# A change to a kernel

A Trainium2 kernel in raw Bass for eight cores. Each change is traced through the code before it is run; then its result is given, and at the end why.

## The inputs

From the reference program:

~~~python
D_MODEL = 1024
BATCH = 16
SEQ = 2048
DEPTH = 2
EPS = 1e-6
POOL_WINDOWS = (2, 4, 8, 16)
POOL_GROUPS = 4
POOL_DH = D_MODEL // 8
POOL_WIDTH = POOL_GROUPS * POOL_DH
CONV_WIDTH = D_MODEL // 2
CONV_K = 3
AB_IN = POOL_WIDTH + 3 * CONV_WIDTH
AB_OUT = POOL_WIDTH + CONV_WIDTH
SGU_CHUNK = 128
SGU_GROUPS = 4
SGU_DH = D_MODEL // 8
SGU_WIDTH = SGU_GROUPS * SGU_DH
SB_HEADS = 8
SB_DH = 64
SB_WIDTH = SB_HEADS * SB_DH
SB_BLOCK = 128
CD_IN = 2 * SGU_WIDTH + 3 * SB_WIDTH
CD_OUT = SGU_WIDTH + SB_WIDTH
D_FF = 4 * D_MODEL
N_AB = (DEPTH + 1) // 2
N_CD = DEPTH // 2
kernel_name = 'hybrid_pool_conv_sgu_stickbreak_trunk'
def setup_inputs(seed: int = 0) -> dict:
    key = jax.random.key(seed)
    ks = jax.random.split(key, 20)
    nrm = jax.random.normal
    f32 = jnp.float32
    res_scale = 1.0 / math.sqrt(2 * DEPTH)
    return {
        'x': nrm(ks[0], (BATCH, SEQ, D_MODEL), f32),
        'mix_norm_g': 1.0 + 0.01 * nrm(ks[1], (DEPTH, D_MODEL), f32),
        'mlp_norm_g': 1.0 + 0.01 * nrm(ks[2], (DEPTH, D_MODEL), f32),
        'ab_w_in': nrm(ks[3], (N_AB, D_MODEL, AB_IN), f32) * D_MODEL ** -0.5,
        'pool_w': nrm(ks[4], (N_AB, POOL_GROUPS, POOL_DH, POOL_DH), f32) * POOL_DH ** -0.5,
        'pool_scale': 1.0 + 0.02 * nrm(ks[5], (N_AB, POOL_GROUPS, POOL_DH), f32),
        'conv_w': nrm(ks[6], (N_AB, CONV_K, CONV_WIDTH), f32) * CONV_K ** -0.5,
        'conv_b': 0.01 * nrm(ks[7], (N_AB, CONV_WIDTH), f32),
        'ab_w_out': nrm(ks[8], (N_AB, AB_OUT, D_MODEL), f32) * AB_OUT ** -0.5 * res_scale,
        'cd_w_in': nrm(ks[9], (N_CD, D_MODEL, CD_IN), f32) * D_MODEL ** -0.5,
        'sgu_norm_g': 1.0 + 0.01 * nrm(ks[10], (N_CD, SGU_WIDTH), f32),
        'sgu_norm_b': 0.01 * nrm(ks[11], (N_CD, SGU_WIDTH), f32),
        'sgu_w': nrm(ks[12], (N_CD, SGU_GROUPS, SGU_CHUNK, SGU_CHUNK), f32) * SGU_CHUNK ** -0.5,
        'sgu_b': 1.0 + 0.01 * nrm(ks[13], (N_CD, SGU_GROUPS, SGU_CHUNK), f32),
        'cd_w_out': nrm(ks[14], (N_CD, CD_OUT, D_MODEL), f32) * CD_OUT ** -0.5 * res_scale,
        'mlp_w1': nrm(ks[15], (DEPTH, D_MODEL, D_FF), f32) * D_MODEL ** -0.5,
        'mlp_w2': nrm(ks[16], (DEPTH, D_FF, D_MODEL), f32) * D_FF ** -0.5 * res_scale,
        'final_norm_g': 1.0 + 0.01 * nrm(ks[17], (D_MODEL,), f32),
    }
~~~

## The kernel

This version passes the check below. Parts that the changes do not touch are left out, as marked.

~~~python
import contextlib
import numpy as np
import concourse.bass as bass
import concourse.mybir as mybir
from concourse.bass_utils import run_bass_kernel_spmd
F32 = mybir.dt.float32
BF16 = mybir.dt.bfloat16
AF = mybir.ActivationFunctionType
ALU = mybir.AluOpType
NCORES = 8
SEQ = 2048
D = 1024
NSEQ = 2
EPS = 1e-6
NEG = -30000.0
# ... lines 16 to 25 stand in the diff
VB = 0.0
GB = 0.0
SB = 0.0
TB = 0.0
WB = 10.0
HB = 0.0
# ... lines 32 to 35 left out
BANKS = {"g": (0, 1, 2, 3), "z": (4, 5), "pv": (6,), "n": (7,), "pool": (4, 5), "u": (0, 1, 2, 3), "d": (0, 1, 2, 3)}
# ... lines 37 to 63 left out
class T:
    __slots__ = ("w", "rs")
    def __init__(self):
        self.w = None
        self.rs = []
class Op:
    __slots__ = ("eng", "fn", "deps", "dma", "dur", "lat", "nbytes", "idx", "late", "start", "end",
                 "sig", "chan", "val", "val2", "vc", "waits", "succ", "npend", "ready", "aset", "boost", "tight")
# ... lines 72 to 81 left out
class Sched:
# ... lines 83 to 93 left out
    def op(self, eng, fn, rd=(), wr=(), dur=0.1, dma=None, nbytes=0, lat=0.0, aset=None, boost=0.0):
        o = Op()
        o.boost = boost
        o.tight = False
        o.eng = eng
        o.fn = fn
        o.dma = dma
        o.dur = dur
        o.lat = lat
        o.nbytes = nbytes
        o.aset = aset
        o.idx = len(self.ops)
        o.sig = dma is not None
        deps = {}
        for t in rd:
            if t.w is not None:
                deps[t.w] = 1
        for t in wr:
            if t.w is not None:
                deps[t.w] = 1
            for r in t.rs:
                deps[r] = 1
        o.deps = list(deps)
        for t in rd:
            t.rs.append(o)
        for t in wr:
            t.w = o
            t.rs = []
        self.ops.append(o)
        return o
# ... lines 124 to 173 left out
        aset = None
# ... lines 175 to 220 left out
    def place_waits(self):
# ... lines 222 to 225 left out
        for o in self.seq:
# ... lines 227 to 249 left out
            o.waits = list(best.values())
# ... lines 251 to 261 left out
    def prepare(self, nc, st, finals):
# ... lines 263 to 268 left out
        def run(name, eng):
            for o in self.by[name]:
# ... lines 271 to 274 left out
                if o.dma is not None:
                    ins.then_inc(dsem[o.dma], 16)
                elif o.sig:
                    ins.then_inc(esem[name], 1)
# ... lines 279 to 287 left out
        self.rs = []
class GOp:
    __slots__ = ("eng", "fn", "waits", "dma", "chan", "val", "sig", "vc", "idx", "val2")
class GSched:
# ... lines 292 to 304 left out
    def op(self, eng, fn, reads=(), writes=(), dma_key=None):
# ... lines 306 to 308 left out
        o.dma = dma_key is not None
        o.sig = o.dma
# ... lines 311 to 335 left out
        o.waits = list(best.values())
# ... lines 337 to 344 left out
        vc = dict(cur)
        vc[o.chan] = o.val
        o.vc = vc
# ... lines 348 to 354 left out
    def prepare(self, st, final_waits=()):
# ... lines 356 to 371 left out
        def run(engname, eng):
            for o in self.ops[engname]:
# ... lines 374 to 377 left out
                if o.sig:
                    if o.dma:
                        ins.then_inc(dsem[o.chan[1]], 16)
                    else:
                        ins.then_inc(esem[engname], 1)
# ... lines 383 to 394 left out
def _prep_weights(inp):
    blocks = []
# ... lines 397 to 438 left out
    cf = np.concatenate([
        gv, rc.reshape(128, 64),
        np.tile(inp["sgu_norm_g"][0].reshape(1, 512), (128, 1)),
        np.tile(inp["sgu_norm_b"][0].reshape(1, 512), (128, 1)),
        np.tile(inp["sgu_b"][0].reshape(1, 512), (128, 1)),
        np.full((128, 512), -0.5, np.float32),
    ], axis=1).astype(np.float32)
    j = np.arange(128)[:, None]
    k = np.arange(128)[None, :]
    ones = np.ones((128, 128), np.float32)
# ... lines 449 to 453 left out
    cb = np.concatenate([ones, ident, nui, nones, negm, poolw], axis=1).astype(np.float32)
# ... lines 455 to 458 left out
def _prep_new(inp):
    def col(v, n):
        return v.reshape(n, 128).T
    cf = np.zeros((128, 144), np.float32)
# ... lines 463 to 465 left out
    cf[:, 40:44] = inp["pool_scale"][0].T
    cf[:, 44:56] = inp["conv_w"][0].reshape(3, 4, 128).transpose(2, 0, 1).reshape(128, 12)
    cf[:, 56:60] = col(inp["conv_b"][0], 4)
    cf[:, 60] = EPS
    cf[:, 61:65] = col(inp["sgu_norm_g"][0], 4)
    cf[:, 65:69] = col(inp["sgu_norm_b"][0], 4)
    cf[:, 69] = -0.5
# ... lines 473 to 484 stand in the diff
        self.nseq = NSEQ
        self.nc = nc
        self.S = GSched(nc)
        self.xT, self.wblk, self.wmov, self.cf_d, self.cb_d, self.sg_d, self.oT = dram
        self.ps = ps
# ... lines 490 to 496 left out
    def sb(self, name, shape, dt, off=None):
# ... lines 498 to 500 left out
        nbytes = n * (4 if dt == F32 else 2)
        nbytes = (nbytes + 31) // 32 * 32
# ... lines 503 to 511 left out
        self.hT, _ = self.sb("hT", [128, 8, SEQ], F32)
        self.xn, _ = self.sb("xn", [128, 8, SEQ], BF16)
        self.mix, _ = self.sb("mix", [128, 8, SEQ], BF16)
        self.wring, _ = self.sb("wring", [128, GRING, 1024], BF16)
        self.cf, _ = self.sb("cfs", [128, 2176], F32)
        self.cb, _ = self.sb("cbs", [128, 1152], BF16)
        self.wmt, _ = self.sb("wmt", [128, 512], BF16)
        self.ms, _ = self.sb("ms", [128, 2, 512], F32)
# ... lines 520 to 534 left out
        self.pb, o = self.sb("pb", [128, SEQ], BF16, off=o)
# ... lines 536 to 538 left out
        self.rt = []
# ... lines 540 to 555 left out
        self.st6, o = self.sb("st6", [128, 4, 8], F32, off=o)
# ... lines 557 to 613 left out
        keep = self.scr_groups[self.scr_cur] if self.scr_cur is not None else []
        self.S.alias([t for t in cur if t not in keep], old)
        self.scr_cur = grp
    def bank(self):
        i = self.bank_rr
        self.bank_rr = (self.bank_rr + 1) % 8
        return i
# ... lines 621 to 660 left out
        S = self.S
# ... lines 662 to 676 left out
        S = self.S
        hT, ms, cf = self.hT, self.ms, self.cf
        sq = self.mix[:, 0:2, :].rearrange("p a (b n) -> p (a b) n", n=512)
        L_sq = [self.L_mix[c][t] for c in range(2) for t in range(4)]
        ones = self.cb[:, 0:128]
# ... lines 682 to 723 left out
    def mlp(self, l):
        S = self.S
        self.rmsnorm(8 + 16 * l)
        self.use_scratch("rt")
        rr = [0]
        for q in range(4):
            for j in range(8):
                def evac(t, bi, j=j):
                    ts = slice(t * 512, (t + 1) * 512)
                    r = rr[0] % 3
                    rr[0] += 1
                    S.op("act", lambda e: e.activation(out=self.rt[r][:], in_=self.bank_ap(bi), func=AF.Relu),
                         reads=[self.L_bank[bi]], writes=[self.L_rt[r]])
                    S.op("act", lambda e: e.activation(out=self.mix[:, j, ts], in_=self.rt[r][:], func=AF.Square),
                         reads=[self.L_rt[r]], writes=[self.L_mix[j][t]])
                self.proj_fm(self.xn, self.L_xn, evac)
            for c in range(8):
                def evac2(t, bi, c=c):
                    ts = slice(t * 512, (t + 1) * 512)
                    S.op("dve", lambda e: e.tensor_tensor(out=self.hT[:, c, ts], in0=self.bank_ap(bi),
                                                          in1=self.hT[:, c, ts], op=ALU.add),
                         reads=[self.L_bank[bi], self.L_h[c][t]], writes=[self.L_h[c][t]])
                self.proj_fm(self.mix, self.L_mix, evac2)
    def layer0(self):
        S = self.S
        cf = self.cf
# ... lines 750 to 752 left out
        T = SEQ
# ... lines 754 to 835 left out
        S = self.S
        cf = self.cf
# ... lines 838 to 911 left out
        ZB = [0, 1]
# ... lines 913 to 975 left out
    def att_item(self, a, ln, h, Tq, b, zi, avb):
        S = self.S
# ... lines 978 to 983 left out
        c0 = max(0, b - 4 * Tq) * 128
        q0 = Tq * 512 + c0
        q1 = (Tq + 1) * 512
        zb = 2 * zi + h
# ... lines 988 to 997 left out
        def zmm(pe, with_t):
# ... lines 999 to 1005 left out
            ins = None
            for i, (l, r) in enumerate(seq):
                ins = pe.matmul(out, lhsT=l, rhs=r, start=(i == 0), stop=(i == n - 1), skip_group_check=True)
            if diag:
                ins = pe.matmul(zp[:, c0:c0 + 128], lhsT=ident, rhs=negm, start=False, stop=True,
# ... lines 1011 to 1050 left out
        return self.S.prepare(st, final_waits=self.out_ops)
class Builder:
    def __init__(self, wseq=None):
        nc = self.nc = bass.Bass("TRN2", target_bir_lowering=False)
        self.S = Sched()
        self.xT = nc.dram_tensor("xT", [NSEQ, D, SEQ], F32, kind="ExternalInput").ap()
        self.wblk = nc.dram_tensor("wblk", [NBLK, 128, 1024], F32, kind="ExternalInput").ap()
        self.wmov = nc.dram_tensor("wmov", [2, 128, 4096], F32, kind="ExternalInput").ap()
        self.cf_d = nc.dram_tensor("cf", [128, 2176], F32, kind="ExternalInput").ap()
        self.cb_d = nc.dram_tensor("cb", [128, 1152], F32, kind="ExternalInput").ap()
# ... lines 1061 to 1070 stand in the diff
        self.oT = nc.dram_tensor("oT", [NSEQ, D, SEQ], F32, kind="ExternalOutput").ap()
        self.ps = [nc.alloc_psum_tensor("ps%d" % i, [128, 1024], F32) for i in range(4)]
        self.off = 16512
        self.lim = 229344
        self.recording = wseq is None
        self.wseq = [] if wseq is None else wseq
# ... lines 1077 to 1087 left out
    def sb(self, name, shape, dt, at=None):
# ... lines 1089 to 1091 left out
        nbytes = (n * (2 if dt == BF16 else 4) + 31) // 32 * 32
        if at is None:
            at = self.off
            self.off += nbytes
            assert self.off <= self.lim, (name, self.off)
        return self.nc.alloc_sbuf_tensor_at(name, list(shape), dt, offset=at), at, at + nbytes
    def alloc(self):
        nc = self.nc
        new = self.sb
        self.h = [new("h%d" % s, [128, 2, 8, 512], F32)[0] for s in range(2)]
        xn = [new("xn%d" % s, [128, 2, 8, 512], BF16) for s in range(2)]
        self.xn = [x[0] for x in xn]
        hid = [new("hid%d" % i, [128, 2, 8, 512], BF16) for i in range(2)]
        self.hid = [x[0] for x in hid]
        mx = [new("mix%d" % i, [128, 2, 8, 512], BF16) for i in range(2)]
# ... lines 1107 to 1127 stand in the diff
        self.K, _, at = new("K", [128, 4, 1024], BF16, at=at)
        self.V, _, at = new("V", [128, 8, 512], BF16, at=at)
        at = hid[0][1]
        self.XB, _, at = new("XB", [128, 1024], F32, at=at)
        self.PR, _, at = new("PR", [128, 1026], F32, at=at)
        self.Y, _, at = new("Y", [128, 1024], F32, at=at)
        self.PA, _, at = new("PA", [128, 1040], F32, at=at)
        self.X1, _, at = new("X1", [128, 1040], F32, at=at)
        self.X2, _, at = new("X2", [128, 1040], F32, at=at)
        self.pb, _, at = new("pb", [128, 1024], BF16, at=at)
        assert at <= hid[1][2]
        self.vnb = new("vnb", [128, 8, 512], BF16, at=hid[1][1])[0]
        self.sgst = new("sgst", [128, 1024], F32, at=tt_at)[0]
# ... lines 1141 to 1153 stand in the diff
        self.t_h = [[[T() for c in range(8)] for t in range(2)] for s in range(2)]
        self.t_xn = [[[T() for c in range(8)] for t in range(2)] for s in range(2)]
        self.t_hid = [[[T() for c in range(8)] for t in range(2)] for i in range(2)]
        self.t_mx = [[[T() for c in range(8)] for t in range(2)] for i in range(2)]
        self.t_ring = [T() for i in range(RING)]
        self.t_TT = [[T(), T()] for i in range(3)]
        self.t_Kh = T()
        self.t_Vh = T()
        self.t_cf, self.t_R, self.t_cb, self.t_wmt, self.t_fl, self.t_sg, self.t_ones, self.t_fm = T(), T(), T(), T(), T(), T(), T(), T()
        self.t_ms = [T(), T()]
        self.t_prh = [[T() for c in range(4)] for s in range(2)]
        self.t_pah = [[T() for c in range(4)] for s in range(2)]
        self.t_AT = [T() for i in range(NAT)]
        self.t_st6 = [T() for i in range(8)]
        self.t_K = [[T() for t in range(2)] for a in range(4)]
        self.t_V = [T() for n in range(8)]
        self.t_XB = [T(), T()]
        self.t_PR, self.t_Y, self.t_PA, self.t_X1, self.t_X2, self.t_pb = T(), T(), [T(), T(), T()], T(), T(), T()
        self.t_vnb = [T() for n in range(8)]
# ... lines 1173 to 1178 stand in the diff
    def mx_all(self, i):
        return [x for t in self.t_mx[i] for x in t]
    def xn_all(self, s):
        return [x for t in self.t_xn[s] for x in t]
    def conv_all(self):
        return self.t_XB + [self.t_PR, self.t_Y] + self.t_PA + [self.t_X1, self.t_X2, self.t_pb]
# ... lines 1185 to 1191 stand in the diff
        self.rr[kind] = i + 1
        return l[i % len(l)]
    def bap(self, i):
        return self.ps[i // 2][:, (i % 2) * 512:(i % 2) * 512 + 512]
    def size(self, key):
        return 2 if key[0] < 2 else (4 if key[2] == 0 else 3)
    def runs(self, pos, n):
        i = pos % RING
        if i + n <= RING:
            return [(i, 0, n)]
        return [(i, 0, RING - i), (0, RING - i, n)]
    def load(self, key, pos, n):
        kind, b, j = key
        S = self.S
        cast = False
        rd = []
        if kind == 2:
            src = self.wcm[b // 2][:, j * 2048:j * 2048 + n * 512]
            rd = self.t_wcm[b][j]
        elif key in self.t_wsc:
            src = self.wsc[b if kind == 0 else NBLK + 4 * b + j]
            rd = [self.t_wsc[key]]
        else:
            cast = True
            src = self.wblk[b] if kind == 0 else self.wmov[b][:, j * 1024:(j + 1) * 1024]
# ... lines 1217 to 1220 left out
        for i, a, e in self.runs(pos, n):
            w = e - a
            out = self.ring[:, i:i + w, :].rearrange("p a b -> p (a b)")
            S.op("pool", (lambda out, sr: (lambda eng: eng.dma_start(out=out, in_=sr)))(out, src[:, a * 512:e * 512]),
                 rd=rd, wr=[self.t_ring[x] for x in range(i, i + w)], dur=0.55, dma=("ring", i),
                 nbytes=w * (115000 if cast else 75000))
# ... lines 1227 to 1231 left out
    def store_ring(self, dst, i, w, t):
        src = self.ring[:, i:i + w, :].rearrange("p a b -> p (a b)")
# ... lines 1234 to 1264 left out
    def rs(self, p):
        return self.ring[:, p % RING, :]
    def rt(self, p):
        return self.t_ring[p % RING]
    def wk(self, pos, k):
        return self.ring[:, pos[k // 4] % RING, (k % 4) * 128:(k % 4) * 128 + 128]
    def mms(self, out, pairs, rd, wr, dur, skip=False):
        def fn(pe):
            ins = None
            n = len(pairs)
            for i, (l, r) in enumerate(pairs):
                ins = pe.matmul(out, lhsT=l, rhs=r, start=(i == 0), stop=(i == n - 1),
                                **({"skip_group_check": True} if skip else {}))
            return ins
        return self.S.op("pe", fn, rd=rd, wr=wr, dur=dur)
    def acc(self, out, l, r, start, stop, rd, wr, dur=0.22):
        return self.S.op("pe", lambda e: e.matmul(out, lhsT=l, rhs=r, start=start, stop=stop), rd=rd, wr=wr, dur=dur)
    def act(self, out, in_, func, rd, wr, n, aset=None, **kw):
        return self.S.op("act", lambda e: e.activation(out=out, in_=in_, func=func, **kw), rd=rd, wr=wr,
                         dur=0.17 + n * 0.00083, aset=aset)
    def tt(self, eng, out, a, b, op, rd, wr, dur):
        return self.S.op(eng, lambda e: e.tensor_tensor(out=out, in0=a, in1=b, op=op), rd=rd, wr=wr, dur=dur)
    def stt(self, out, a, sc, b, op0, op1, rd, wr, dur=0.8, eng="dve"):
        return self.S.op(eng, lambda e: e.scalar_tensor_tensor(out=out, in0=a, scalar=sc, in1=b, op0=op0, op1=op1),
                         rd=rd, wr=wr, dur=dur)
    def ts(self, eng, out, a, s1, s2, op0, op1, rd, wr, dur):
        kw = {} if op1 is None else {"op1": op1}
        return self.S.op(eng, lambda e: e.tensor_scalar(out=out, in0=a, scalar1=s1, scalar2=s2, op0=op0, **kw),
                         rd=rd, wr=wr, dur=dur)
    def cp(self, eng, out, a, rd, wr, dur):
        return self.S.op(eng, lambda e: e.tensor_copy(out=out, in_=a), rd=rd, wr=wr, dur=dur)
    def proj(self, key, src, t_src, evac, tiles=(0, 1), fine=False, hold=False, kind="g"):
# ... lines 1297 to 1313 left out
        S = self.S
# ... lines 1315 to 1358 left out
        TT, tT = self.TT, self.t_TT
# ... lines 1360 to 1420 left out
        m, tm = self.mx[0], self.t_mx[0]
        self.tsum(self.xn[s], self.t_xn[s], [m[:, 0, 0:4, :], m[:, 0, 4:8, :], m[:, 1, 0:4, :]],
                  [tm[0][0:4], [tm[0][4:6], tm[0][6:8]], [tm[1][0:2], tm[1][2:4]]])
    def up_strassen(self, s, base, q):
        X, tX = self.xn[s], self.t_xn[s]
        m, tm = self.mx[0], self.t_mx[0]
        hd, td = self.hid[q % 2], self.t_hid[q % 2]
        def group(g):
# ... lines 1429 to 1431 left out
            def prod(kind, hs, rhs, trhs, start, stop=True):
# ... lines 1433 to 1437 left out
                def fn(pe):
                    ins = None
                    for i, (l, r) in enumerate(pairs):
                        ins = pe.matmul(out, lhsT=l, rhs=r, start=start and i == 0, stop=(i == 3), skip_group_check=True)
# ... lines 1442 to 1493 left out
    def pairs(self, s, base, X, tX, eng, kind):
# ... lines 1495 to 1498 left out
        for c in range(0, 8, 2):
            steps += self.pair_std(base + c, s, c, X, tX, eng, kind)
        return [], steps
    def setup(self):
        S = self.S
        S.op("dve", lambda e: e.memset(self.ones[:], 1.0), wr=[self.t_ones], dur=0.1)
        S.op("sp", lambda e: e.dma_start(out=self.cf[:], in_=self.ncf_d), wr=[self.t_cf], dur=0.4, dma="cf", nbytes=73728,
             boost=1000.0)
        self.load_x(0, 0, (0,))
        self.load_x(0, 0, (1,), [self.t_h[0][0][5]])
        self.prefetch()
        S.op("pool", lambda e: e.dma_start(out=self.cb[:, 128:640], in_=self.ncb_d[:, 128:640]), rd=[self.t_h[0][1][5]],
# ... lines 1511 to 1519 stand in the diff
             dur=0.4, dma="bsb", nbytes=262144)
        self.tt("dve", self.wmt[:], self.sgst[:, 0:512], self.sgst[:, 512:1024], ALU.mult, [self.t_sg], [self.t_wmt], 0.7)
        S.alias([x for y in self.t_TT for x in y], [self.t_sg])
        bi = self.bank("n")
        self.mms(self.bap(bi), [(self.ones[:], self.wmt[:])], [self.t_ones, self.t_wmt], [self.t_bank[bi]], 0.3)
        ba = self.bap(bi)
        for g in range(4):
# ... lines 1527 to 1537 stand in the diff
        steps = []
        def squares(q):
            def f():
                r = range(q * 4, q * 4 + 4)
                self.act(xn[:, t, q * 4:q * 4 + 4, :], h[:, t, q * 4:q * 4 + 4, :], AF.Square,
                         [th[c] for c in r], [tx[c] for c in r], 2048)
            return f
        st = {}
        def sums():
            self.tt("dve", xn[:, t, 0:4, :], xn[:, t, 0:4, :], xn[:, t, 4:8, :], ALU.add, tx, tx[0:4], 1.22)
            self.tt("dve", xn[:, t, 0:2, :], xn[:, t, 0:2, :], xn[:, t, 2:4, :], ALU.add, tx[0:4], tx[0:2], 0.69)
            self.tt("dve", xn[:, t, 0, :], xn[:, t, 0, :], xn[:, t, 1, :], ALU.add, tx[0:2], tx[0:1], 0.43)
# ... lines 1550 to 1561 left out
        def rstd1():
# ... lines 1563 to 1571 left out
            self.act(self.ms[m][:], self.bap(bi), AF.Ln, [self.t_bank[bi], self.t_cf], [self.t_ms[m]], 512, aset="ln",
                     scale=1.0 / D, bias=self.cf[:, 60:61])
# ... lines 1574 to 1598 left out
        def square(c):
            def f():
                self.act(xn[:, t, c, :], h[:, t, c, :], AF.Square, [th[c]], [tx[c]], 512)
                if final is not None:
                    self.act(h[:, t, c, :], h[:, t, c, :], AF.Copy, [th[c], self.t_cf], [th[c]], 512,
                             scale=self.cf[:, gcol + c:gcol + c + 1])
# ... lines 1605 to 1610 left out
    def layer0_in(self, s, p, m, tiles=(0, 1), first=True, last=True):
        S = self.S
        mx, tm = self.mx[m], self.t_mx[m]
        xn, tx = self.xn[s], self.t_xn[s]
        cf = self.cf
        XB, PR, Y, PA, X1, X2, pb = self.XB, self.PR, self.Y, self.PA, self.X1, self.X2, self.pb
# ... lines 1617 to 1620 left out
        more = p == 0 or tiles[-1] == 0
# ... lines 1622 to 1737 left out
    def mlp(self, s, l, quarters=4, alone=False, mk=None):
# ... lines 1739 to 1767 left out
        def ups(q):
            b0 = base + q * 16
# ... lines 1770 to 1778 left out
        segs = [ups(0) + ups(1)]
        if alone and base in self.t_wcm:
# ... lines 1781 to 1806 left out
    def layer1_in(self, s, p):
        S = self.S
        mx, tm = self.mx[0], self.t_mx[0]
        xn, tx = self.xn[s], self.t_xn[s]
        cf = self.cf
        def mov(which, evac):
            slots = []
            def chunk(n):
                def f():
# ... lines 1816 to 1821 stand in the diff
                    pairs = [(xn[:, t, k, c0:c0 + 128], self.rs(slots[k])) for k in range(8)]
                    self.mms(self.bap(bi), pairs, [self.rt(x) for x in slots] + tx[t], [self.t_bank[bi]], MM8)
                    evac(n, bi)
                    if n == 7:
                        self.release(slots)
                return f
            return [chunk(n) for n in range(8)]
        def ev_v(n, bi):
            self.cp("dve", self.V[:, n, :], self.bap(bi), [self.t_bank[bi]], [self.t_V[n]], 0.69)
        def qk(a):
            def ev_q(t, bi):
                self.act(mx[:, t, 4 + a, :], self.bap(bi), AF.Copy, [self.t_bank[bi]], [tm[t][4 + a]], 512)
# ... lines 1834 to 1855 left out
        def gate(t, g):
            def f():
# ... lines 1858 to 1860 left out
                def fn(pe):
                    ins = None
                    for n in range(4):
                        ins = pe.matmul(ba[:, n * 128:(n + 1) * 128], lhsT=self.vnb[:, t * 4 + n, g * 128:(g + 1) * 128],
# ... lines 1865 to 1879 left out
        for a in range(4):
            steps += qk(a)
        steps += sv + [u(g) for g in range(4)]
        def last():
            for f in gates:
# ... lines 1885 to 1894 stand in the diff
        def begin():
# ... lines 1896 to 1905 stand in the diff
            def f():
                n0 = len(S.ops)
                unit1(a, t, qb)
                for o in S.ops[n0:]:
                    if o.eng == "act":
                        o.boost = SB
                    if o.eng == "dve":
                        o.boost = TB
            def unit1(a, t, qb):
                i = t * 4 + qb
                gi = p * 8 + i
# ... lines 1917 to 1973 stand in the diff
                vb = [(jj, b) for jj, b in enumerate(blocks) if b >= 0]
                def fv(pe):
                    ins = None
# ... lines 1977 to 1991 stand in the diff
            for t in range(2):
                for qb in range(4):
                    steps.append(unit(a, t, qb))
# ... lines 1995 to 2004 stand in the diff
    def weave(self, main, side, upto=1.0, after=0.0):
        total = sum(self.wgt.get(f, 1.0) for f in main)
        m = len(side)
        done = 0
        acc = 0.0
        for f in main:
            f()
            acc += self.wgt.get(f, 1.0)
            x = (acc / total - after) / (upto - after)
            want = min(m, max(0, int(m * x + 1e-9)))
            while done < want:
                side[done]()
                done += 1
        for g in side[done:]:
            g()
    def program(self):
        self.setup()
        for p in range(2):
            if p == 0:
                for f in self.norm_tile(0, 0, 0, fine=True) + self.norm_tile(0, 1, 0):
                    f()
                m0, l0 = self.layer0_in(0, 0, 0)
                self.weave(m0[:2], [])
                self.weave(m0[2:], [lambda: self.load_x(1, 0, (0, 1), [self.t_xn[0][1][7]])] + self.norm(1, 0))
            else:
                m0, l0 = self.layer0_in(0, 1, 0)
                self.weave(m0, self.norm_tile(1, 1, 32, final=0) + [lambda: self.load_x(1, 1, (1,))]
                           + self.norm_tile(1, 0, 0) + self.norm_tile(1, 1, 0))
            l0()
            m1, l1 = self.layer0_in(1, p, 1)
            self.weave(m1[:8] + self.out_proj(0, 0, 0), [])
            self.weave(m1[8:], self.norm(0, 8))
# ... lines 2037 to 2048 stand in the diff
            e1()
            m = self.mlp(0, 1)
            self.weave(sum(m[:4], []), self.attention(1, p), upto=0.75)
            self.weave(self.out_proj(1, 1, 0), [])
            self.weave(sum(m[4:], []), self.norm(1, 24), upto=0.5)
            if p == 0:
# ... lines 2055 to 2061 stand in the diff
                self.weave(d1, self.norm_tile(1, 0, 32, final=0) + [lambda: self.load_x(1, 1, (0,))])
            else:
                self.weave(d1, self.norm_tile(1, 0, 32, final=1))
        for f in self.norm_tile(1, 1, 32, final=1, fine=True):
            f()
        self.flag()
# ... lines 2068 to 2077 stand in the diff
        self.flag_op.sig = True
    def build(self):
        nc = self.nc
        S = self.S
        S.order()
        S.place_waits()
        with contextlib.ExitStack() as st:
            run, wait_for = S.prepare(nc, st, self.finals)
            gbar = st.enter_context(nc.semaphore("gbar"))
            dram = (self.xT, self.wblk, self.wmov, self.cf_d, self.cb_d, self.sg_d, self.oT)
            general = GeneralBuilder(nc, dram, self.ps).build(st)
# ... lines 2089 to 2135 left out
~~~

## The check

Each version is built for the chip and then run in the instruction-level simulator with its race detector on. The run must end, and the outputs must be finite and agree with the reference within bounds. A version can fail by a data race, a semaphore race, a deadlock, NaN or inf, wrong values, a read of memory that it has not written, or a refusal by the build. The simulator fills memory that was never written with NaN and refuses most reads of bytes that still belong to an earlier tile.

## Change 1, to the kernel above

~~~diff
--- before.py
+++ after.py
@@ -16,10 +16,13 @@
 ENGS = ("pe", "act", "dve", "pool", "sp")
 NBLK = 172
 GRING = 5
-RING = 12
+RING = 16
 NAT = 5
 OUTS = False
 MM8 = 1.735
+CTAIL = 2.0 ** -70
+OFLOOR = 2.0 ** -76
+VCEIL = 3.9
 RB = 20.0
 NB = 10.0
 ZB = 20.0
@@ -473,12 +476,12 @@
     for g, wdw in enumerate((2, 4, 8, 16)):
         cf[:, 80 + g * 16:96 + g * 16] = 1.0 / np.minimum(np.arange(16) + 1, wdw)
     bsb = np.ascontiguousarray(np.broadcast_to(inp["sgu_b"][0].reshape(1, 512), (128, 512))).astype(np.float32)
-    floor = np.zeros((128, 2, 384), np.float32)
+    floor = np.zeros((128, 2, 256), np.float32)
     q = np.arange(128)[:, None]
     k = np.arange(128)[None, :]
-    floor[:, :, 256:] = (k >= q).astype(np.float32)[:, None, :]
+    floor[:, :, 128:] = (k >= q).astype(np.float32)[:, None, :]
     cb = np.concatenate([np.ones((128, 128), np.float32), inp["pool_w"][0].transpose(1, 0, 2).reshape(128, 512),
-                         floor.reshape(128, 768)], axis=1).astype(np.float32)
+                         floor.reshape(128, 512)], axis=1).astype(np.float32)
     return dict(ncf=cf, bsb=bsb, ncb=cb)
 class GeneralBuilder:
     def __init__(self, nc, dram, ps):
@@ -1061,10 +1064,10 @@
         self.sg_d = nc.dram_tensor("sg", [128, 1024], F32, kind="ExternalInput").ap()
         self.ncf_d = nc.dram_tensor("ncf", [128, 144], F32, kind="ExternalInput").ap()
         self.bsb_d = nc.dram_tensor("bsb", [128, 512], F32, kind="ExternalInput").ap()
-        self.ncb_d = nc.dram_tensor("ncb", [128, 1408], F32, kind="ExternalInput").ap()
+        self.ncb_d = nc.dram_tensor("ncb", [128, 1152], F32, kind="ExternalInput").ap()
         self.wsc = nc.dram_tensor("wsc", [NBLK + 8, 128, 1024], BF16, kind="Internal").ap()
         self.wcm = nc.dram_tensor("wcm", [NBLK // 2, 128, 3584], BF16, kind="Internal").ap()
-        self.kvd = nc.dram_tensor("kvd", [2, 128, 2048], BF16, kind="Internal").ap()
+        self.kvd = nc.dram_tensor("kvd", [2, 128, 1024], BF16, kind="Internal").ap()
         self.t_wsc = {}
         self.t_wcm = {}
         self.t_kvd = [[T(), T()], [T(), T()]]
@@ -1107,21 +1110,24 @@
         self.mx = [x[0] for x in mx]
         self.ring = new("ring", [128, RING, 512], BF16)[0]
         self.TT, tt_at, _ = new("TT", [128, 3, 4, 512], BF16)
-        self.Kh = new("Kh", [128, 4, 256], BF16)[0]
-        self.Vh = new("Vh", [128, 2, 512], BF16)[0]
+        self.Kh = new("Kh", [128, 4, 128], BF16)[0]
+        self.Vh = new("Vh", [128, 512], BF16)[0]
         self.cf = new("cfs", [128, 144], F32)[0]
         self.R = new("R", [128, 4, 128], F32)[0]
-        self.cb = new("cbs", [128, 1408], BF16)[0]
+        self.cb = new("cbs", [128, 1152], BF16)[0]
         self.wmt = new("wmt", [128, 512], BF16)[0]
         self.ones = new("ones", [128, 128], BF16)[0]
         self.ms = [new("ms%d" % i, [128, 512], F32)[0] for i in range(2)]
-        self.flags = new("flags", [128, 208], F32)[0]
+        self.flags = new("flags", [128, 224], F32)[0]
         self.fl2 = new("fl2", [128, 8], F32)[0]
         self.fl3 = new("fl3", [128, 2], BF16)[0]
         self.fl4 = new("fl4", [128, 2], mybir.dt.int32)[0]
         self.prh = [new("prh%d" % s, [128, 4, 2], F32)[0] for s in range(2)]
         self.pah = [new("pah%d" % s, [128, 4, 16], F32)[0] for s in range(2)]
-        self.AT = [new("AT%d" % i, [128, 6, 128], BF16)[0] for i in range(NAT)]
+        self.AT = [new("AT%d" % i, [128, 4, 128], BF16)[0] for i in range(NAT)]
+        self.om = new("om", [128, 512], BF16)[0]
+        self.t_om = T()
+        self.t_vs = T()
         self.st6 = new("st6", [128, 8, 8], F32)[0]
         self.cT = [new("cT%d" % i, [128, 512], F32, at=mx[0][1] + 12288 + i * 2048)[0] for i in range(2)]
         at = mx[1][1]
@@ -1141,13 +1147,15 @@
         self.keep = [[None, None], [None, None]]
         self.C = [[None, None], [None, None]]
         self.A = [[None, None], [None, None]]
+        self.sq = [[None, None], [None, None]]
         self.stg = [[], []]
         for s in range(2):
             at = xn[s][1]
             for j in range(2):
-                self.keep[s][j], _, at = new("keep%d%d" % (s, j), [128, 768], F32, at=at)
-                self.C[s][j], _, at = new("C%d%d" % (s, j), [128, 768], F32, at=at)
-                self.A[s][j], _, at = new("A%d%d" % (s, j), [128, 768], BF16, at=at)
+                self.keep[s][j], _, at = new("keep%d%d" % (s, j), [128, 512], F32, at=at)
+                self.C[s][j], _, at = new("C%d%d" % (s, j), [128, 512], F32, at=at)
+                self.A[s][j], _, at = new("A%d%d" % (s, j), [128, 512], BF16, at=at)
+                self.sq[s][j], _, at = new("sq%d%d" % (s, j), [128, 512], BF16, at=at)
             assert at <= xn[s][2]
             for j in range(8):
                 self.stg[s].append(new("stg%d%d" % (s, j), [128, 512], F32, at=xn[s][1] + j * 2048)[0])
@@ -1173,6 +1181,7 @@
         self.t_keep = [T(), T()]
         self.t_C = [T(), T()]
         self.t_A = [T(), T()]
+        self.t_sq = [T(), T()]
         self.t_bank = [T() for i in range(8)]
     def hid_all(self, i):
         return [x for t in self.t_hid[i] for x in t]
@@ -1185,7 +1194,7 @@
     def kv_all(self):
         return [x for a in self.t_K for x in a] + self.t_V
     def att_all(self):
-        return self.t_keep + self.t_C + self.t_A
+        return self.t_keep + self.t_C + self.t_A + self.t_sq
     def bank(self, kind):
         l = BANKS[kind]
         i = self.rr.get(kind, 0)
@@ -1511,9 +1520,10 @@
              wr=[self.t_cb], dur=0.55, dma="cb", nbytes=120000)
         for i in range(NAT):
             S.op("pool", (lambda i: (lambda e: e.memset(self.AT[i][:], 0.0)))(i), wr=[self.t_AT[i]], dur=0.75)
+        S.op("dve", lambda e: e.memset(self.om[:], 1.0), wr=[self.t_om], dur=0.2)
     def setup2(self):
         S = self.S
-        S.op("pool", lambda e: e.dma_start(out=self.cb[:, 640:1408], in_=self.ncb_d[:, 640:1408]), rd=[self.t_mx[0][0][0]], wr=[self.t_fm], dur=0.55,
+        S.op("pool", lambda e: e.dma_start(out=self.cb[:, 640:1152], in_=self.ncb_d[:, 640:1152]), rd=[self.t_mx[0][0][0]], wr=[self.t_fm], dur=0.55,
              dma="fm", nbytes=170000)
         S.op("sp", lambda e: e.dma_start(out=self.sgst[:], in_=self.sg_d), rd=[self.t_mx[0][0][0]], wr=[self.t_sg], dur=0.4, dma="sg", nbytes=524288)
         S.op("sp", lambda e: e.dma_start(out=self.R[:].rearrange("p g t -> p (g t)"), in_=self.bsb_d), rd=[self.t_mx[0][0][0]], wr=[self.t_R],
@@ -1527,11 +1537,13 @@
             self.stt(self.R[:, g, :], ba[:, g * 128:(g + 1) * 128], self.cf[:, 65 + g:66 + g], self.R[:, g, :],
                      ALU.mult, ALU.add, [self.t_bank[bi], self.t_cf, self.t_R], [self.t_R], 0.35)
     def load_x(self, s, p, tiles=(0, 1), after=()):
+        w = 1 if s == 0 else 2
         for t in tiles:
-            for c in range(8):
-                src = self.xT[s, c * 128:(c + 1) * 128, p * 1024 + t * 512:p * 1024 + (t + 1) * 512]
-                self.S.op("sp", (lambda t, c, src: (lambda e: e.dma_start(out=self.h[s][:, t, c, :], in_=src)))(t, c, src),
-                          rd=list(after), wr=[self.t_h[s][t][c]], dur=0.45, dma=("h", s, t, c), nbytes=262144)
+            for c in range(0, 8, w):
+                src = self.xT[s, c * 128:(c + w) * 128, p * 1024 + t * 512:p * 1024 + (t + 1) * 512].rearrange(
+                    "(a p) n -> p a n", a=w)
+                self.S.op("sp", (lambda t, c, src: (lambda e: e.dma_start(out=self.h[s][:, t, c:c + w, :], in_=src)))(t, c, src),
+                          rd=list(after), wr=self.t_h[s][t][c:c + w], dur=0.45, dma=("h", s, t, c), nbytes=262144 * w)
     def norm_tile(self, s, t, gcol, final=None, fine=False):
         S = self.S
         h, xn, th, tx = self.h[s], self.xn[s], self.t_h[s][t], self.t_xn[s][t]
@@ -1816,6 +1828,8 @@
                     if n == 0:
                         for j in range(4):
                             slots.extend(self.take((1, which, j)))
+                        if which == 1 and s == 0 and p == 0:
+                            self.vbound(slots)
                     t = n // 4
                     c0 = (n % 4) * 128
                     bi = self.bank("g")
@@ -1885,10 +1899,27 @@
                 f()
             S.alias(self.hid_all(1), self.t_vnb)
         return steps, last
+    def vbound(self, slots):
+        S = self.S
+        TT = self.TT[:].rearrange("p a b n -> p (a b) n")
+        for k in range(8):
+            self.act(TT[:, k, :], self.rs(slots[k]), AF.Square, [self.rt(slots[k])], [self.t_TT[k // 4][k % 4 // 2]], 512)
+        bi = self.bank("n")
+        self.mms(self.bap(bi), [(self.ones[:], TT[:, k, :]) for k in range(8)],
+                 self.t_TT[0] + self.t_TT[1] + [self.t_ones], [self.t_bank[bi]], MM8)
+        f = self.fl2
+        S.op("dve", lambda e: e.tensor_reduce(out=f[:, 2:3], in_=self.bap(bi), axis=mybir.AxisListType.X, op=ALU.max),
+             rd=[self.t_bank[bi]], wr=[self.t_vs], dur=0.7)
+        g = self.cf[:, 16:24]
+        g2 = self.st6[:, 0, :]
+        self.tt("dve", g2, g, g, ALU.mult, [self.t_cf], [self.t_st6[0]], 0.1)
+        S.op("dve", lambda e: e.tensor_reduce(out=f[:, 3:4], in_=g2, axis=mybir.AxisListType.X, op=ALU.max),
+             rd=[self.t_st6[0]], wr=[self.t_vs], dur=0.1)
+        self.tt("dve", f[:, 2:3], f[:, 2:3], f[:, 3:4], ALU.mult, [self.t_vs], [self.t_vs], 0.1)
     def attention(self, s, p):
         S = self.S
         mx, tm = self.mx[0], self.t_mx[0]
-        floor = self.cb[:, 640:1408]
+        floor = self.cb[:, 640:1152]
         steps = []
         cnt = [0]
         pv = {}
@@ -1896,10 +1927,10 @@
             S.alias(self.att_all(), self.xn_all(s))
             if p == 1:
                 kd = self.kvd[s]
-                S.op("sp", lambda e: e.dma_start(out=self.Kh[:], in_=kd[:, 0:1024].rearrange("p (a n) -> p a n", a=4)),
-                     rd=[self.t_kvd[s][0]], wr=[self.t_Kh], dur=0.4, dma=("kvl", 0), nbytes=262144)
-                S.op("sp", lambda e: e.dma_start(out=self.Vh[:].rearrange("p a n -> p (a n)"), in_=kd[:, 1024:2048]),
-                     rd=[self.t_kvd[s][1]], wr=[self.t_Vh], dur=0.4, dma=("kvl", 1), nbytes=262144)
+                S.op("sp", lambda e: e.dma_start(out=self.Kh[:], in_=kd[:, 0:512].rearrange("p (a n) -> p a n", a=4)),
+                     rd=[self.t_kvd[s][0]], wr=[self.t_Kh], dur=0.4, dma=("kvl", 0), nbytes=131072)
+                S.op("sp", lambda e: e.dma_start(out=self.Vh[:], in_=kd[:, 512:1024]),
+                     rd=[self.t_kvd[s][1]], wr=[self.t_Vh], dur=0.4, dma=("kvl", 1), nbytes=131072)
             for j in range(2):
                 S.op("pool", (lambda j: (lambda e: e.memset(self.A[s][j][:], 0.0)))(j), wr=[self.t_A[j]], dur=0.75)
         def unit(a, t, qb):
@@ -1917,57 +1948,56 @@
                 u = cnt[0]
                 cnt[0] += 1
                 j = u % 2
-                c0 = max(0, 2 - gi) * 128
+                c0 = max(0, 1 - gi) * 128
                 keep, C, A = self.keep[s][j], self.C[s][j], self.A[s][j]
                 tk, tC, tA = self.t_keep[j], self.t_C[j], self.t_A[j]
-                blocks = [gi - 2 + jj for jj in range(3)]
+                blocks = [gi - 1, gi]
                 segs = []
                 nh = sum(1 for b in blocks if 0 <= b < p * 8)
                 if nh:
-                    b0 = max(0, gi - 2) - (p * 8 - 2)
-                    segs.append((c0, c0 + nh * 128, lambda hp: self.Kh[hp, a, b0 * 128:(b0 + nh) * 128]))
-                m0 = max(p * 8, gi - 2) - p * 8
+                    segs.append((0, 128, lambda hp: self.Kh[hp, a, :]))
+                m0 = max(p * 8, gi - 1) - p * 8
                 m1 = i + 1
-                segs.append((384 - (m1 - m0) * 128, 384, lambda hp: self.K[hp, a, m0 * 128:m1 * 128]))
-                zb = BANKS["z"]
-                zt = [self.t_bank[x] for x in zb]
+                segs.append((256 - (m1 - m0) * 128, 256, lambda hp: self.K[hp, a, m0 * 128:m1 * 128]))
+                zb = self.bank("z")
+                zt = [self.t_bank[zb]]
                 def fz(pe):
                     ins = None
                     for lo, hi, src in segs:
                         for hh in range(2):
                             hp = slice(hh * 64, hh * 64 + 64)
-                            ins = pe.matmul(self.bap(zb[hh])[:, lo:hi], lhsT=mx[hp, t, 4 + a, qb * 128:(qb + 1) * 128],
+                            ins = pe.matmul(self.bap(zb)[:, hh * 256 + lo:hh * 256 + hi], lhsT=mx[hp, t, 4 + a, qb * 128:(qb + 1) * 128],
                                             rhs=src(hp), start=True, stop=True, skip_group_check=True)
                     return ins
                 rk = [self.t_K[a][x // 4] for x in range(m0, m1)] + ([self.t_Kh] if nh else [])
-                S.op("pe", fz, rd=rk + [tm[t][4 + a]], wr=zt, dur=0.35, boost=ZB)
-                z2 = self.ps[zb[0] // 2][:].rearrange("p (b n) -> p b n", b=2)
+                S.op("pe", fz, rd=rk + [tm[t][4 + a]], wr=zt, dur=0.25, boost=ZB)
+                z2 = self.bap(zb).rearrange("p (b n) -> p b n", b=2)
                 k2 = keep[:].rearrange("p (b n) -> p b n", b=2)
-                self.act(k2[:, :, c0:384], z2[:, :, c0:384], AF.Sigmoid, zt, [tk], 2 * (384 - c0), aset="sig", scale=-0.125)
+                self.act(k2[:, :, c0:256], z2[:, :, c0:256], AF.Sigmoid, zt, [tk], 2 * (256 - c0), aset="sig", scale=-0.125)
                 if c0 == 0:
                     S.op("dve", lambda e: e.tensor_tensor_scan(out=C[:, ::-1], data0=keep[:, ::-1], data1=floor[:, ::-1],
                                                                initial=1.0, op0=ALU.mult, op1=ALU.max),
-                         rd=[tk, self.t_fm], wr=[tC], dur=1.75)
+                         rd=[tk, self.t_fm], wr=[tC], dur=1.25)
                 else:
                     for hh in range(2):
-                        lo, hi = hh * 384 + c0, hh * 384 + 384
+                        lo, hi = hh * 256 + c0, hh * 256 + 256
                         S.op("dve", (lambda lo, hi: (lambda e: e.tensor_tensor_scan(
                             out=C[:, lo:hi][:, ::-1], data0=keep[:, lo:hi][:, ::-1], data1=floor[:, lo:hi][:, ::-1],
                             initial=1.0, op0=ALU.mult, op1=ALU.max)))(lo, hi),
                              rd=[tk, self.t_fm], wr=[tC], dur=0.2 + 0.0021 * (hi - lo))
                 C2 = C[:].rearrange("p (b n) -> p b n", b=2)
                 A2 = A[:].rearrange("p (b n) -> p b n", b=2)
-                if gi > 2:
+                if gi > 1:
                     self.nfl = self.rr.get("fl", 0)
                     self.rr["fl"] = self.nfl + 2
                     fo = self.flags[:, self.nfl:self.nfl + 2].rearrange("p (b n) -> p b n", b=2)
                     self.cp("pool", fo, C2[:, :, 0:1], [tC], [self.t_fl], 0.5)
-                self.tt("dve", A2[:, :, c0:383], C2[:, :, c0 + 1:384], C2[:, :, c0:383], ALU.subtract, [tC], [tA],
-                        0.15 + 0.00105 * 2 * (383 - c0))
+                self.tt("dve", A2[:, :, c0:255], C2[:, :, c0 + 1:256], C2[:, :, c0:255], ALU.subtract, [tC], [tA],
+                        0.15 + 0.00105 * 2 * (255 - c0))
                 ai = self.rr.get("AT", 0) % NAT
                 self.rr["AT"] = ai + 1
                 S.op("sp", lambda e: e.dma_start_transpose(out=self.AT[ai][:], in_=A[:]), rd=[tA], wr=[self.t_AT[ai]],
-                     dur=1.4, dma=("AT", ai), nbytes=300000, lat=1.2)
+                     dur=1.2, dma=("AT", ai), nbytes=220000, lat=1.2)
                 if qb == 0:
                     pv["b"] = self.bank("pv")
                 pb = pv["b"]
@@ -1977,15 +2007,21 @@
                     for n, (jj, b) in enumerate(vb):
                         for hh in range(2):
                             vc = slice(a * 128 + hh * 64, a * 128 + hh * 64 + 64)
-                            lt = self.V[:, b - p * 8, vc] if b >= p * 8 else self.Vh[:, b - p * 8 + 2, vc]
+                            lt = self.V[:, b - p * 8, vc] if b >= p * 8 else self.Vh[:, vc]
                             ins = pe.matmul(self.bap(pb)[hh * 64:hh * 64 + 64, qb * 128:(qb + 1) * 128], lhsT=lt,
-                                            rhs=self.AT[ai][:, hh * 3 + jj, :], start=(n == 0), stop=(n == len(vb) - 1),
+                                            rhs=self.AT[ai][:, hh * 2 + jj, :], start=(n == 0), stop=(n == len(vb) - 1),
                                             skip_group_check=True)
                     return ins
                 rv = [self.t_V[b - p * 8] for jj, b in vb if b >= p * 8] + ([self.t_Vh] if nh else [])
-                S.op("pe", fv, rd=rv + [self.t_AT[ai]], wr=[self.t_bank[pb]], dur=0.4, boost=VB)
+                S.op("pe", fv, rd=rv + [self.t_AT[ai]], wr=[self.t_bank[pb]], dur=0.27, boost=VB)
                 if qb == 3:
                     self.cp("dve", mx[:, t, 4 + a, :], self.bap(pb), [self.t_bank[pb]], [tm[t][4 + a]], 0.69)
+                    q0 = 256 if gi < 8 and t == 0 else 0
+                    k = a % 2
+                    sq = self.sq[s][k]
+                    self.act(sq[:, q0:512], mx[:, t, 4 + a, q0:512], AF.Square, [tm[t][4 + a]], [self.t_sq[k]], 512)
+                    self.tt("dve", self.om[:, q0:512], self.om[:, q0:512], sq[:, q0:512], ALU.min, [self.t_sq[k], self.t_om],
+                            [self.t_om], 0.43)
             return f
         steps.append(begin)
         for a in range(4):
@@ -1995,10 +2031,10 @@
         def end():
             if p == 0:
                 kd = self.kvd[s]
-                S.op("sp", lambda e: e.dma_start(out=kd[:, 0:1024].rearrange("p (a n) -> p a n", a=4), in_=self.K[:, :, 768:1024]),
-                     rd=[x[1] for x in self.t_K], wr=[self.t_kvd[s][0]], dur=0.4, dma=("kvs", 0), nbytes=262144)
-                S.op("sp", lambda e: e.dma_start(out=kd[:, 1024:2048], in_=self.V[:, 6:8, :].rearrange("p a n -> p (a n)")),
-                     rd=self.t_V[6:8], wr=[self.t_kvd[s][1]], dur=0.4, dma=("kvs", 1), nbytes=262144)
+                S.op("sp", lambda e: e.dma_start(out=kd[:, 0:512].rearrange("p (a n) -> p a n", a=4), in_=self.K[:, :, 896:1024]),
+                     rd=[x[1] for x in self.t_K], wr=[self.t_kvd[s][0]], dur=0.4, dma=("kvs", 0), nbytes=131072)
+                S.op("sp", lambda e: e.dma_start(out=kd[:, 512:1024], in_=self.V[:, 7, :]),
+                     rd=self.t_V[7:8], wr=[self.t_kvd[s][1]], dur=0.4, dma=("kvs", 1), nbytes=131072)
             S.alias(self.xn_all(s), self.att_all())
         steps.append(end)
         return steps
@@ -2037,12 +2073,12 @@
             l1()
             if p == 0:
                 self.setup2()
-            self.weave(sum(self.mlp(0, 0, alone=True), []), [])
+            self.weave(sum(self.mlp(0, 0), []), [])
             self.weave(self.out_proj(1, 0, 1), self.norm(0, 16))
             i0, e0 = self.layer1_in(0, p)
             self.weave(i0, self.norm(1, 8), upto=0.7)
             e0()
-            self.weave(sum(self.mlp(1, 0, mk=None if p else "pool"), []), self.attention(0, p), upto=0.75)
+            self.weave(sum(self.mlp(1, 0), []), self.attention(0, p), upto=0.75)
             self.weave(self.out_proj(0, 1, 0), self.norm(1, 16))
             i1, e1 = self.layer1_in(1, p)
             self.weave(i1, self.norm(0, 24), upto=0.7)
@@ -2055,7 +2091,7 @@
                 side = self.norm(0, 32, final=0) + [lambda: self.load_x(0, 1)] + self.norm(0, 0)
             else:
                 side = self.norm(0, 32, final=1)
-            self.weave(sum(self.mlp(1, 1, 3, alone=True, mk=None if p else "dve"), []), side)
+            self.weave(sum(self.mlp(1, 1, 3), []), side)
             d0, d1 = self.down_tiles(1, 1, 3)
             self.weave(d0, [])
             if p == 0:
@@ -2068,10 +2104,17 @@
     def flag(self):
         S = self.S
         n = self.rr["fl"]
-        t2, t3, t4 = T(), T(), T()
-        S.op("dve", lambda e: e.tensor_reduce(out=self.fl2[:, 0:1], in_=self.flags[:, 0:n], axis=mybir.AxisListType.X, op=ALU.max),
+        f = self.fl2
+        t1, t2, t3, t4 = T(), T(), T(), T()
+        S.op("dve", lambda e: e.tensor_reduce(out=f[:, 0:1], in_=self.flags[:, 0:n], axis=mybir.AxisListType.X, op=ALU.max),
              rd=[self.t_fl], wr=[t2], dur=0.4)
-        self.ts("dve", self.fl3[:, 0:1], self.fl2[:, 0:1], 0.0, None, ALU.is_gt, None, [t2], [t3], 0.1)
+        S.op("dve", lambda e: e.tensor_reduce(out=f[:, 1:2], in_=self.om[:], axis=mybir.AxisListType.X, op=ALU.min),
+             rd=[self.t_om], wr=[t1], dur=0.7)
+        self.ts("dve", f[:, 4:5], f[:, 0:1], CTAIL, None, ALU.is_gt, None, [t2], [t2], 0.1)
+        self.ts("dve", f[:, 5:6], f[:, 1:2], OFLOOR, None, ALU.is_lt, None, [t1], [t1], 0.1)
+        self.ts("dve", f[:, 6:7], f[:, 2:3], VCEIL, None, ALU.is_gt, None, [self.t_vs], [self.t_vs], 0.1)
+        self.tt("dve", f[:, 4:5], f[:, 4:5], f[:, 5:6], ALU.max, [t1, t2], [t2], 0.1)
+        self.tt("dve", self.fl3[:, 0:1], f[:, 4:5], f[:, 6:7], ALU.max, [t2, self.t_vs], [t3], 0.1)
         bi = self.bank("n")
         self.mms(self.bap(bi)[:, 0:1], [(self.ones[:], self.fl3[:, 0:1])], [t3, self.t_ones], [self.t_bank[bi]], 0.1)
         self.flag_op = self.cp("dve", self.fl4[:, 0:1], self.bap(bi)[:, 0:1], [self.t_bank[bi]], [t4], 0.1)
~~~

### Trace

1. Hunks in order.
- Constants: `RING` 12 to 16; new `CTAIL`, `OFLOOR`, `VCEIL`.
- `_prep_new`: `floor` becomes [128,2,256], `ncb` 1152 columns.
- DRAM: `ncb` 1152, `kvd` [2,128,1024].
- `alloc`: `Kh` [128,4,128], `Vh` [128,512], `cb` 1152, `flags` 224, `AT` [128,4,128]; new `om`, `t_om`, `t_vs`.
- `keep`, `C`, `A` 512 wide; new `sq[s][j]` inside `xn[s]`; `t_sq` joins `att_all`.
- `setup`: memset of `om`. `setup2`: `cb[:, 640:1152]`.
- `load_x`: two chunks per DMA for s=1.
- `mov`: calls the new `vbound`, which touches `TT`, bank 7, `fl2`, `st6`.
- `attention`: window of 2 key blocks instead of 3; z output in one bank from `self.bank("z")`; Square into `sq`, min into `om`; smaller `kvd` copies.
- `program`: `alone` and `mk` dropped from three `mlp` calls.
- `flag`: three tests merged into `fl3`.

2. Space. `ring` grows 4×1024 = 4096 bytes, `om` 1024, `flags` 64: +5184. `Kh` and `Vh` shrink 1024 each, `cb` 512, `AT` 5×512 = 2560: −5120. Net +64 bytes. The total against `lim` is not formed here. Inside `xn[s]` (16384 bytes): 2×(2048+2048+1024+1024) = 12288, so the assert holds.

3. `flags` count. Each unit with `gi > 1` takes 2 columns. p=0: gi 2..7, 6 units × 4 values of a × 2 = 48. p=1: 8 × 4 × 2 = 64. Two sequences: 224, equal to the new width. The old rule `gi > 2` gives (40+64)×2 = 208, the old width. The last write covers columns 222:224.

4. `load_x`, s=1, c = 0,2,4,6: source rows c×128..(c+2)×128 rearranged to [128,2,512], destination `h[1][:, t, c:c+2, :]`, `wr` lists both trackers. Each DMA keeps a key `("h", s, t, c)` of its own. Shapes agree.

5. Window indices. gi=0: c0=128, blocks [−1,0], nh=0, segment (128,256) from `K[..., 0:128]`. gi=3: m0=2, m1=4, segment (0,256). gi=8 (p=1, i=0): nh=1, segments (0,128) from `Kh`, which holds `K[:, :, 896:1024]`, block 7, and (128,256) with m0=0, m1=1. gi=15: m0=6, m1=8. `Vh` holds `V[:, 7, :]`. `AT[:, hh*2+jj, :]` stays within 0..3. Is every read column written? At gi=0 the Sigmoid, scans and subtract touch c0:256 only, and `A` columns 0:128 and 255 per head come from the memset in `begin`. gi=0 recurs at u = 0, 8, 16, 24, all j=0, so for a=1..3 `A[s][0]` columns 0:128 hold earlier values; `vb` drops b=−1, so `fv` never multiplies them.

6. The z matmuls. Old line: `self.bap(zb[hh])[:, lo:hi]`, head 0 in bank 4 and head 1 in bank 5. New line: `self.bap(zb)[:, hh * 256 + lo:hh * 256 + hi]`, with `zb` = 4, 5, 4, … per unit, both heads in one bank. Operands: `lhsT=mx[hp, ...]` and `rhs=src(hp)` with `hp` = 0:64 for hh=0 and 64:128 for hh=1. The Trainium skill, "TensorE: Matmul & The Clock Gate", states that the row tile position follows the start partition of `lhsT` and `rhs`, and that matmuls in distinct row groups run concurrently. So hh=0 is row tile 0 and hh=1 is row tile 64.

7. First unit: s=0, p=0, a=0, t=0, qb=0. `fz` issues hh=0 into bank 4 columns 128:256, then hh=1 into bank 4 columns 384:512. `lhsT` has 128 columns, so both write partitions 0..127, all four quadrants. Does anything separate the two? Both are emitted inside one `fn` of one `S.op("pe", fz, ...)`; waits belong to the op as a whole and `then_inc` goes on the returned last instruction. No wait can stand between hh=0 and hh=1. The Trainium skill, "PSUM — Partial Sum Buffer", states that different row tiles cannot access one bank at the same time, that software must synchronise them, and that two such writes into one bank × quadrant raise the collision error. Disjoint columns do not help, since the conflict goes by bank and quadrant. In-order completion of matmuls does not stop their overlap. This is a PSUM bank conflict, present in every unit: gi=3 writes 0:256 and 256:512, gi=8 does it twice.

8. Written-bits in that bank. Every z matmul has `start=True, stop=True`, so each clears bits and overwrites its own columns, and nothing accumulates. The values would be right apart from step 7. In `fv` the two heads write partitions 0:64 and 64:128 of bank 6 with full 128-row operands: column tiles on different quadrants, each with `start=(n == 0)`.

9. `vbound`. It runs only at which=1, s=0, p=0, n=0, after four `take` calls of size 2, so `slots` has 8 entries. `TT[:, k, :]` for k=0..7 maps to `t_TT[0][0..1]` and `t_TT[1][0..1]`; the matmul reads all four. `setup2` has already aliased `t_TT` over `t_sg`. Bank 7 is tracked by `t_bank[7]`. `st6[:, 0, :]` is [128,8], written under `t_st6[0]` before the reduce. `f[:, 2:3]` and `f[:, 3:4]` are chained through `t_vs`, since `op` adds an edge for each write after write. The reduce reads PSUM on VectorE, which is legal.

10. `sq` and `om`. `sq` lies in `xn[s]` and `t_sq` is aliased by `begin` and `end`. The Square reads `mx[:, t, 4+a, q0:512]` after the copy through `tm[t][4+a]`, and the min reads the same q0:512 range it wrote. `om` is set to 1.0 under `t_om` before its first read. `t_sq[k]` is shared between sequences, whose attention phases are recorded one after the other.

11. `flag`. Columns 0,1,4,5,6 of `fl2` are each written before use, through t1, t2 and `t_vs`. If a test fires, the general path takes over; the branch lines are left out. For `VCEIL`: column sums of squared V weights are near 1.0±0.044, times max g² near 1.07, far below 3.9. `OFLOOR` fires only on an output below 2^−38 in magnitude. The carry after 128 or more keys is a product of sigmoids, about e^−100 typically against 2^−70 = e^−48.5, so truncation error is small, and a larger tail raises the flag.

12. Dropped `alone` and `mk`: the body of `mlp` and the ring logic for `RING = 16` are left out.

13. Weighing. Indices, aliases and the new buffers close. The one fault shown by the printed lines is step 7: two row tiles writing one PSUM bank back to back with no wait, on every schedule, first at the first attention unit, bank 4. The 64 extra bytes could matter at build, but that total was not formed. The forecast is a data race of the PSUM bank conflict kind.

Verdict before the run: it fails with a data race (chance of passing: 22 in 100).

### Result

The version failed with a data race.

~~~text
PsumBankConflict: PSUM bank conflict (core 0): PE WRITE(ps2) and the earlier PE WRITE(ps2) both use PSUM bank 4, partitions 0-31, and nothing orders them: the earlier instruction is PE instruction #2095 and engine PE is only synchronized with PE instructions through #2074. PSUM collision: two Tensor Engine matmuls from different row tiles (stationary operands at SBUF partitions 0 and 64, tiling mode 64x128) write the same PSUM bank quadrant (partitions 0-127 and 0-127) without ordering. The PE array runs different row tiles of one tiling mode concurrently; on trn2 this is NRT error 1004 (PSUM_COLLISION) at 4 or more fp32 columns per matmul and silently wrong sums at 1-2 columns.
Prior Instruction I-2627 :  PE Matmult out=[dt.float32@ps2_set+128:[[1024, 128], [1, 128]]] in=[dt.bfloat16@K_79_set:[[4096, 64], [1, 128]], dt.bfloat16@mix0_49_set+2048:[[8192, 64], [1, 128]]] start_tensor_calc=True stop_tensor_calc=True tile_size=(64, 128) tile_position=(0, 0) 
Current Instruction I-2628 :  PE Matmult out=[dt.float32@ps2_set+384:[[1024, 128], [1, 128]]] in=[dt.bfloat16@K_79_set+262144:[[4096, 64], [1, 128]], dt.bfloat16@mix0_49_set+526336:[[8192, 64], [1, 128]]] start_tensor_calc=True stop_tensor_calc=True tile_size=(64, 128) tile_position=(64, 0) 
~~~

## Trying a fix

Step 7 found it. Instructions I-2627 and I-2628 are the `hh=0` and `hh=1` matmuls of `fz`: tile positions (0, 0) and (64, 0), ps2+128 and ps2+384, both bank 4. Each row tile gets its own bank, 4 and 5, because the scheduler places no wait inside one op.

~~~diff
--- before.py
+++ after.py
@@ -1960,6 +1960,6 @@
                 m1 = i + 1
                 segs.append((256 - (m1 - m0) * 128, 256, lambda hp: self.K[hp, a, m0 * 128:m1 * 128]))
-                zb = self.bank("z")
-                zt = [self.t_bank[zb]]
+                zb = BANKS["z"]
+                zt = [self.t_bank[x] for x in zb]
                 def fz(pe):
                     ins = None
@@ -1967,10 +1967,10 @@
                         for hh in range(2):
                             hp = slice(hh * 64, hh * 64 + 64)
-                            ins = pe.matmul(self.bap(zb)[:, hh * 256 + lo:hh * 256 + hi], lhsT=mx[hp, t, 4 + a, qb * 128:(qb + 1) * 128],
+                            ins = pe.matmul(self.bap(zb[hh])[:, lo:hi], lhsT=mx[hp, t, 4 + a, qb * 128:(qb + 1) * 128],
                                             rhs=src(hp), start=True, stop=True, skip_group_check=True)
                     return ins
                 rk = [self.t_K[a][x // 4] for x in range(m0, m1)] + ([self.t_Kh] if nh else [])
                 S.op("pe", fz, rd=rk + [tm[t][4 + a]], wr=zt, dur=0.25, boost=ZB)
-                z2 = self.bap(zb).rearrange("p (b n) -> p b n", b=2)
+                z2 = self.ps[zb[0] // 2][:].rearrange("p (b n) -> p b n", b=2)
                 k2 = keep[:].rearrange("p (b n) -> p b n", b=2)
                 self.act(k2[:, :, c0:256], z2[:, :, c0:256], AF.Sigmoid, zt, [tk], 2 * (256 - c0), aset="sig", scale=-0.125)
~~~

Head 0 now writes only bank 4 and head 1 only bank 5. Both trackers are in `zt`, so the Sigmoid and the next unit's `fz` are ordered on both. `z2` has a head stride of 512 and its slice `c0:256` reads exactly the written columns. No space or semaphore is added, and the build already fitted. The remaining risk is a later fault in `flag`, the halved `kvd` copies or the ring lines left out. Chance of passing: 80 in 100.

The patched version passed the check.

The run confirms that the patched version passes the whole check in the simulator; it was not run on a chip. The patch cures the fault, since each bank now receives one row tile. It gives up the alternation of units between banks 4 and 5, so each unit's `fz` waits for the previous unit's Sigmoid. `fv` needs no mending: its operands span all 128 partitions. The other hunks passed together, none alone.

## Why change 1 failed

The rule comes from the Trainium skill, "PSUM — Partial Sum Buffer": different row tiles must not access one PSUM bank at once, and software has to keep them apart. The kernel before the change issued the same unsynchronised pair, protected by `self.bap(zb[hh])`, which gave each head its own bank.

A chip would be harmed too: that page reports error 1004 from 4 fp32 columns per matmul, and these write 128.

The trace in hindsight. The trace's forecast was right. Steps 6 and 7 decided it, and both hold. The trace named no second fault, and none showed once the first was mended. Step 2 left the space total unformed, step 11 (branch to the general path) and step 12 (`mlp` body, ring logic) rested on left-out lines, and step 11's carry size was an estimate. The build accepted the 64 extra bytes. The patched version keeps `RING = 16`, `vbound`, `sq`, `om` and the dropped `alone` and `mk`, and passes with all of them together. Whether a flag test fired in that run is not shown.

To carry over. When a change packs matmul outputs that had separate PSUM banks into one bank, check the start partition of each matmul's `lhsT` and `rhs`. If they differ, the matmuls are different row tiles; where they are of one tiling mode and their outputs also share a 32-partition quadrant, as here, they need separate banks, or a wait or an explicit drain between them. Disjoint columns and queue order do not protect them.
